# A change to a kernel

A Trainium2 kernel in raw Bass. Each change is traced through the code before it is run; then its result is given, and at the end why.

## The inputs

From the reference program:

~~~python
D_MODEL = 1024
BATCH = 1
SEQ = 1024
DEPTH = 1
HEAD_DIM = 64
N_SWA_HEADS = 8
N_SWA_KV = 2
WINDOW = 128
BLOCK = 128
N_DSA_HEADS = 4
N_IDX_HEADS = 4
IDX_DIM = 64
TOPK_MAX = 256
N_MEM_HEADS = 4
MEM_LEN = 256
N_BRANCH = 3
D_FF = 4 * D_MODEL
ROPE_THETA = 10000.0
EPS = 1e-6
SWA_WIDTH = N_SWA_HEADS * HEAD_DIM
SWA_KV_WIDTH = N_SWA_KV * HEAD_DIM
DSA_WIDTH = N_DSA_HEADS * HEAD_DIM
MEM_WIDTH = N_MEM_HEADS * HEAD_DIM
IN_SPLITS = (SWA_WIDTH, SWA_KV_WIDTH, SWA_KV_WIDTH,
             DSA_WIDTH, HEAD_DIM, HEAD_DIM,
             N_IDX_HEADS * IDX_DIM, IDX_DIM, N_IDX_HEADS,
             MEM_WIDTH, N_BRANCH * D_MODEL)
D_IN = sum(IN_SPLITS)
D_MIX = D_MODEL
D_MLSTM = D_MIX // 2
D_POOL = D_MIX - D_MLSTM
N_MLSTM_HEADS = 4
HEAD_DIM_2 = D_MLSTM // N_MLSTM_HEADS
POOL_WINDOWS = (2, 4, 8, 16)
N_POOL_GROUPS = len(POOL_WINDOWS)
POOL_GROUP_DIM = D_POOL // N_POOL_GROUPS
N_DIRS = 2
N_GATE_COLS = N_DIRS * 2 * N_MLSTM_HEADS
D_FF_2 = 4 * D_MODEL
CHUNK = 128
def setup_inputs(seed=0):
    out = dict(first_inputs(seed))
    for name, value in second_inputs(seed + 1).items():
        if name != "x":
            out[name + "_2"] = value
    return out
def setup_inputs(seed=0):
    import zlib
    import numpy as np
    out = dict(_drawn_inputs(seed))
    spreads = {}
    factors = {'g_mix': 5.251,
     'b_gate': 8.0,
     'sinks': 33.816,
     'g_mem': 8.0,
     'g_mlp': 2.777,
     'b_igate_2': 41.58,
     'g_head_2': 5.01}
    for name, (base, spread) in spreads.items():
        noise = np.random.default_rng([zlib.crc32(name.encode()), seed]).standard_normal(out[name].shape)
        drawn = base * np.exp(spread * noise) if base else spread * noise
        out[name] = __import__('jax').numpy.asarray(drawn.astype(out[name].dtype))
    for name, factor in factors.items():
        out[name] = (out[name] * factor).astype(out[name].dtype)
    return out
~~~

## The kernel

This version passes the check below. Parts that the changes do not touch are left out, as marked.

~~~python
import numpy as np
import concourse.bass as bass
from concourse import mybir
from contextlib import ExitStack
def build(nc, a, out):
    f32, f32r, i32 = mybir.dt.float32, mybir.dt.float32r, mybir.dt.int32
    ALU = mybir.AluOpType
    ACT = mybir.ActivationFunctionType
    AX = mybir.AxisListType
    ds = bass.ds
    P = 128
    S, D = 1024, 1024
    NT, KT = S // P, D // P
    HALF = 512
# ... lines 15 to 19 left out
    FC = 8
# ... lines 21 to 30 left out
    x1_d = nc.dram_tensor("x1_scratch", (P, NT, D), f32).ap()
    mod_d = nc.dram_tensor("mod_scratch", (24, 256), f32).ap()
    rows_d = nc.dram_tensor("rows_scratch", (2, 8, S), f32).ap()
    so_d = nc.dram_tensor("sig_o_scratch", (512, S), f32).ap()
    yh_d = nc.dram_tensor("yb_hi_scratch", (512, S), f32).ap()
    yl_d = nc.dram_tensor("yb_lo_scratch", (512, S), f32).ap()
    ctx = ExitStack()
    with ctx:
        BASE = (nc.sbuf_base + 31) // 32 * 32
        def at(name, shape, dt, offset):
            return nc.alloc_sbuf_tensor_at(name, shape, dt, offset=BASE + offset)
# ... lines 42 to 48 left out
        SLOT = 32768
        s0, s1, s2, s3 = [SLOT0 + i * SLOT for i in range(4)]
        MISC = SLOT0 + 4 * SLOT
# ... lines 52 to 54 left out
        mcur = [MISC]
# ... lines 56 to 88 left out
        hss = misc("hss", [P, 3, 32])
        nd = misc("nd", [P, 2, 4])
        smask = misc("smask", [P, 256])
        rowv = misc("rowv", [P, D])
        c_gmix, c_gmem, c_bgate, c_gmlp, c_gmix2, c_gffn2, c_ghead, c_pool, c_c = \
# ... lines 94 to 134 left out
        ptd = [at("dsa_probsT0", [P, 8, P], f32, s3), at("dsa_probsT1", [P, 8, P], f32, mcur[0] - 4096)]
        oT = [act_pair("oT0", s0), act_pair("oT1", s1)]
# ... lines 137 to 144 left out
        xs = at("xs", [P, NT, D], f32, s0)
        xn = at("xn", [P, NT, D], f32, s1)
        junk1 = at("junk1", [P, D], f32, s1 + 28672)
        junk2 = at("junk2", [P, D], f32, s3 + 28672)
        rowf = at("last_gain", [P, D], f32, s3 + 24576)
        h2 = [act_pair("h2_0", s2), act_pair("h2_1", s3)]
        hid = [(at(f"hid{h}_hi", [P, 4, HALF], f32r, s1 + h * 16384),
                at(f"hid{h}_lo", [P, 4, HALF], f32r, s1 + h * 16384 + 8192)) for h in range(2)]
        qhT = at("qhT", [P, 4, S], f32, s0)
        khT = at("khT", [P, 4, S], f32, s0 + 16384)
        vx = at("vx", [P, NT, 4, P + 1], f32, s1)
        PADDED = S + 16
        up = at("up", [P, PADDED], f32, s1 + 16544)
        tp = [at("pool_a", [P, PADDED], f32, s1 + 20704), at("pool_b", [P, PADDED], f32, s1 + 24864)]
        yb = [(at(f"yb{i}_hi", [P, 512], f32r, s1 + 20704 + 4160 * i),
               at(f"yb{i}_lo", [P, 512], f32r, s1 + 22752 + 4160 * i)) for i in range(2)]
        wp = at("wp", [P, 4, P], f32, s1 + 29536)
# ... lines 162 to 167 stand in the diff
        rrev = at("row_cm_rev", [8, S], f32, s2 + 24576)
        rtmp = at("row_tmp", [8, S], f32, s2 + 28672)
        hsum = [at("hsum0", [P, 4, 512], f32, s2 + 8192), at("hsum1", [P, 4, 512], f32, s3 + 8192)]
        Cx = at("Cx", [P, 2, 4, P + 1], f32, s1 + 16544)
        vw = at("vw", [P, 2, 4, P + 1], f32, s1 + 20704)
        Nx = at("Nx", [P, 2, 4, P + 1], f32, s1 + 24864)
        kn = [at(f"kn{c}", [P, 512], f32, (s2 if c < 4 else s3 + 16384) + 2048 * (c % 4)) for c in range(8)]
        Ew = at("Ew", [P, 2, 512], f32, s3 + 24576)
        ROWV = mcur[0] - 4096
# ... lines 177 to 179 left out
        qc = at("qcols", [P, 3, 8, 8], f32, ROWV + 512)
        bc = at("bcast", [P, 8, 17], f32, ROWV + 1280)
# ... lines 182 to 188 stand in the diff
        def sem(name):
            return ctx.enter_context(nc.semaphore(name))
        w_in = [sem(f"w_in{i}") for i in range(NRAW)]
        w_hi, w_lo = sem("w_hi"), sem("w_lo")
        group_done, group_free = sem("group_done"), sem("group_free")
        vec_in, mem_in, mask_made, ident_made, ifr_made = [sem(n) for n in
            ("vec_in", "mem_in", "mask_made", "ident_made", "ifr_made")]
        x_in = [sem(f"x_in{i}") for i in range(4)]
        n_ss, n_v, n_sq, n_rs, n_xn, n_tr, n_hi, n_lo = [sem("norm_" + n) for n in
            ("sums", "inv", "sqrt", "rstd", "xn", "tr", "hi", "lo")]
        pos_f, cols_tr, cols_ok, tab = sem("pos_f"), sem("cols_tr"), sem("cols_ok"), sem("tab")
        tab_r, tab_s = sem("tab_r"), sem("tab_s")
        r_ab, r_q, r_tr, r_ev, qm_raw = [sem(n) for n in ("rope_ab", "rope_q", "rope_tr", "rope_ev", "qm_raw")]
        kvm_ev = sem("kvm_ev")
        at_sc, at_s, at_mx, at_ex, at_p, at_tr, at_pt, at_pv, at_oh, at_ol = [sem("at_" + n) for n in
            ("sc", "s", "mx", "ex", "p", "tr", "pt", "pv", "oh", "ol")]
        at_od = [sem("at_od0"), sem("at_od1")]
        bg_ok = sem("bg_ok")
        ada_r, ada_t = sem("ada_rows"), sem("ada_tr")
        chain = sem("chain")
        is_sc, is_r, is_s = sem("isc_scores"), sem("isc_relu"), sem("isc_sum")
        g_sig, g_out = sem("gate_sig"), [sem("gate_out0"), sem("gate_out1")]
        d_sc, d_s, d_mx, d_ex, d_p, d_tr, d_pt, d_pv, d_oh, d_ol = [sem("dsa_" + n) for n in
            ("sc", "s", "mx", "ex", "p", "tr", "pt", "pv", "oh", "ol")]
        sel_done = sem("sel_done")
        ada_in, ada_mm, ada_e, ada_c, ada_ok = [sem("ada_in0"), sem("ada_in1")], sem("ada_mm"), sem("ada_e"), sem("ada_c"), sem("ada_ok")
        o_in = sem("o_in")
        row_in, x_gain, x_kept = sem("row_in"), sem("x_gain"), sem("x_kept")
        n_mod = sem("norm_mod")
        so_out = [sem("so_out0"), sem("so_out1")]
        wp_in, p_in, p_mix, p_mm, p_hi, p_lo, p_out = [sem("pool_" + n) for n in
            ("w", "in", "mix", "mm", "hi", "lo", "out")]
        gb_in, c_made, vx_one, l_g2, l_rev, l_tr, l_rows, l_e, l_l, l_mp, l_colt, l_colj, l_col, l_ec, l_ce = [
            sem("lstm_" + n) for n in ("gb", "const", "one", "g2", "rev", "tr", "rows", "e", "l", "mp", "colt", "colj",
                                       "col", "ec", "ce")]
        m_s, m_b, m_e, m_x, m_vw, m_sw, m_p1, m_p2, m_nf, m_h, m_p3, m_c = [sem("rec_" + n) for n in
            ("s", "b", "e", "x", "vw", "sw", "p1", "p2", "nf", "h", "p3", "c")]
# ... lines 226 to 233 stand in the diff
        st_in, st_m, st_s, st_hi, st_lo = [sem("st_in0"), sem("st_in1")], sem("st_m"), sem("st_s"), sem("st_hi"), sem("st_lo")
        xs_in, x_add = [sem("xs_in0"), sem("xs_in1")], sem("x_add")
        f_hi, f_lo, f_r, _ = sem("ff_hi"), sem("ff_lo"), sem("ff_relu"), None
# ... lines 237 to 242 left out
        C_PS, C_PD, C_OUT, C_FF = 11, 12, 13, 15
        GG, GP, GO, GF = 36, 84, 132, 148
        ISC = [(b, h) for b in range(2, NT) for h in range(4)]
        DSA = [(b, h) for b in range(NT) for h in range(4)]
        gstage = [at(f"gstage{i}", [P, 512], f32, mcur[0] - 4096 + 2048 * i) for i in range(2)]
        C_V, C_G, C_O, C_U, C_K, C_QH, C_OUT2, C_FF2 = 31, 32, 33, 34, 35, 36, 37, 39
        GV, GG2, GOO, GU, GQ, GO2, GF2 = 340, 348, 352, 360, 376, 384, 400
        MU = [(s_, d) for s_ in range(8) for d in range(2)]
        C_MEM, C_Q, C_KVQ, C_QM, C_IDX, C_GATE = 0, 1, 2, 3, 4, 5
        WIDTH = {C_QM: 256, C_IDX: 452, C_G: P}
        FIRST = [kpieces(a["w_mem_kv"][0], 0, 512), kpieces(w1, 0, 512), kpieces(w1, 512, 512),
                 kpieces(w1, 1476, 256), kpieces(w1, 1024, 452)]
        UNITS = [("swa", b, g) for b in range(NT) for g in range(2)] + [("mem", b, 0) for b in range(NT)]
# ... lines 256 to 258 left out
        def _(sp):
# ... lines 260 to 265 left out
            for j in range(4):
                sp.dma_start(xin[:, 2 * j:2 * j + 2, :], x_v[:, 2 * j:2 * j + 2, :]).then_inc(x_in[j], 16)
# ... lines 268 to 303 left out
            for n in range(16):
# ... lines 305 to 311 left out
                if n == 8:
                    sp.wait_ge(group_done, GP + 24)
                    for t in range(5):
                        sp.dma_start(xs[:, t, :], x_v[:, t, :]).then_inc(xs_in[0], 16)
# ... lines 316 to 319 left out
            for t in range(5, 8):
                sp.dma_start(xs[:, t, :], x_v[:, t, :]).then_inc(xs_in[1], 16)
            load_chunk(C_OUT + 1, kpieces(a["w_out"][0], 512, 512))
            def load_ff(c0, win, wout):
                with sp.Fori(0, FC) as i:
                    for p in range(8):
                        load_piece(2 * i + c0, p, win[p * P:(p + 1) * P, ds(i * 512, 512)])
                    for p in range(8):
                        load_piece(2 * i + c0 + 1, p, wout[ds(i * 512 + (p // 2) * P, P), (p % 2) * 512:(p % 2 + 1) * 512])
            load_ff(C_FF, a["w_mlp_in"][0], a["w_mlp_out"][0])
            win2 = a["w_in_2"][0]
            load_chunk(C_V, kpieces(win2, 1024, 512))
            for t in range(NT):
                sp.wait_ge(x_gain, t + 1)
                sp.dma_start(x1_d[:, t, :], xs[:, t, :]).then_inc(x_kept, 16)
            load_chunk(C_G, kpieces(win2, 2048, P))
# ... lines 336 to 343 left out
            load_chunk(C_QH, kpieces(win2, 0, 512))
            load_chunk(C_OUT2, kpieces(a["w_out_2"][0], 0, 512))
            sp.wait_ge(group_done, GO2)
# ... lines 347 to 349 left out
            load_chunk(C_OUT2 + 1, kpieces(a["w_out_2"][0], 512, 512))
            sp.wait_ge(m_h, 16)
            sp.wait_ge(p_out, 16 * 16)
# ... lines 353 to 370 stand in the diff
                sp.wait_ge(x_gain, 9 + t)
                sp.dma_start(o_v[:, t, :], xs[:, t, :]).then_inc(out_done, 16)
            sp.wait_ge(out_done, 16 * 8)
        @block.gpsimd
        def _(pool):
# ... lines 376 to 386 left out
            for i in range(32):
                f = float(np.power(np.float32(10000.0), -np.float32(i) / np.float32(32), dtype=np.float32))
                last = nc.gpsimd.memset(ifr[:, i:i + 1], f)
            last.then_inc(ifr_made, 1)
# ... lines 391 to 393 left out
            def rotate(o, h0, n, m, dup):
                for lo, op in ((0, ALU.subtract), (32, ALU.add)):
                    x = A[:, h0:h0 + n, lo:lo + 32]
                    y = B[:, h0:h0 + n, 32 - lo:64 - lo]
# ... lines 398 to 431 left out
            def split_lo(c, par):
                for p in range(8):
                    pool.wait_ge(w_hi, 8 * c + p + 1)
                    nc.gpsimd.tensor_tensor(W[par][1][:, p, :], raw[:, p % NRAW, :], W[par][0][:, p, :].bitcast(f32),
                                            ALU.subtract).then_inc(w_lo, 1)
# ... lines 437 to 442 left out
            pool.dma_start(brows[:, :], a["b_ada_2"][0].rearrange("(n c) -> n c", c=256)).then_inc(b_in, 16)
            pool.wait_ge(ada_r, 1)
            pool.dma_start(mod_d, mrows[:, :]).then_inc(mod_out, 16)
            for n in range(16):
                G = stage[n // 8][n % 2]
                pool.wait_ge(st_m, n + 1)
                nc.gpsimd.tensor_tensor(G[:, 0, :], G[:, 0, :], G[:, 1, :], ALU.add).then_inc(st_s, 1)
                pool.wait_ge(st_s, 2 * n + 1)
                nc.gpsimd.tensor_tensor(G[:, 0, :], G[:, 0, :], G[:, 2, :], ALU.add).then_inc(st_s, 1)
# ... lines 452 to 477 left out
            for g in range(4):
                for h in range(2):
                    pool.wait_ge(p_lo, 2 * g + h + 1)
                    for d, o in ((yh_d, yb[g % 2][0]), (yl_d, yb[g % 2][1])):
                        pool.dma_start(d[g * P:(g + 1) * P, h * HALF:(h + 1) * HALF], o[:, :].bitcast(f32)).then_inc(p_out, 16)
            pool.wait_ge(group_done, GO2)
# ... lines 484 to 493 left out
            for m, (s_, d) in enumerate(MU[:14]):
                if m >= 2:
                    pool.wait_ge(m_p3, m - 1)
                c = 7 * d + s_ * (1 - 2 * d)
                for h in range(4):
                    l = nc.gpsimd.tensor_scalar(vw[:, d, h, :], vx[:, c, h, :], ec[:, 1, s_, 4 * d + h:4 * d + h + 1],
# ... lines 500 to 505 stand in the diff
            row(rowv, mod_row(5))
            pool.wait_ge(group_done, GF2 + 24 * (FC - 1) + 8)
            row(rowf, a["g_final_2"].rearrange("(o n) -> o n", o=1))
        @block.scalar
        def _(act):
            A_ = nc.scalar.activation
            def split_hi(c, par, used):
                for p in range(8):
                    act.wait_ge(w_in[p % NRAW], 16 * (2 * c + p // NRAW + 1))
                    if p == 0 and used is not None:
                        act.wait_ge(group_done, used)
                    n = WIDTH.get(c, 512) if isinstance(c, int) else 512
                    A_(W[par][0][:, p, 0:n], raw[:, p % NRAW, 0:n], ACT.Copy).then_inc(w_hi, 1)
            def norm_sums(src, tiles, base, first, n0):
                for j, t in enumerate(tiles):
                    if n0 + j:
                        act.wait_ge(n_ss, n0 + j)
                    if first(j) is not None:
                        act.wait_ge(*first(j))
                    A_(junk[:, :], src[:, j, :], ACT.Square, accum_out=ss[:, base + j:base + j + 1]).then_inc(n_ss, 1)
            def norm_hi(n0, groups):
                for n, (dst, gain, w) in enumerate(groups):
                    act.wait_ge(n_tr, n0 + n + 1)
                    A_(dst, XB[(n0 + n) % 4][:, 0:w], ACT.Copy, scale=cols[:, gain:gain + 1]).then_inc(n_hi, 1)
            norm_sums(memx, range(2), 8, lambda j: (mem_in, 16) if j == 0 else None, 0)
            norm_sums(xin, range(8), 0, lambda j: (x_in[j // 2], 16) if j % 2 == 0 else None, 2)
# ... lines 532 to 561 left out
            def att_exp(u):
# ... lines 563 to 565 left out
                for i in range(4):
                    A_(pr[:, u % 3, i, 0:nk], pr[:, u % 3, i, 0:nk], ACT.Exp, bias=nm[:, u % 2, i:i + 1],
                       accum_out=rs[:, u % 2, i:i + 1])
# ... lines 569 to 643 left out
            def dsa_exp(u):
# ... lines 645 to 647 left out
                A_(pd[:, u % 3, 0:n], pd[:, u % 3, 0:n], ACT.Exp, bias=nm[:, 0, u % 3:u % 3 + 1],
                   accum_out=rs[:, 0, u % 3:u % 3 + 1]).then_inc(d_ex, 1)
# ... lines 650 to 669 left out
            for n in range(16):
                h, j = n // 8, n % 8
                if n == 15:
                    split_hi(C_OUT, 1, GO)
                act.wait_ge(st_s, 2 * n + 2)
                A_(mT[h][0][:, j, :], stage[h][n % 2][:, 0, :], ACT.Copy).then_inc(st_hi, 1)
            split_hi(C_OUT + 1, 0, GO)
            split_hi(C_FF, 1, GO + 8)
            def stats(j, h, junk, ready):
                for q in range(4):
                    t = 4 * h + q
                    act.wait_ge(*ready(t))
                    act.wait_ge(n_ss, 10 + 4 * j + q)
# ... lines 683 to 692 stand in the diff
                        act.wait_ge(group_done, i * 24 + (g0 + n + 1))
                        A_(x, x, ACT.Relu).then_inc(f_r, 1)
                        act.wait_ge(f_r, 2 * m + 1)
                        A_(x, x, ACT.Square).then_inc(f_r, 1)
                        act.wait_ge(f_r, 2 * m + 2)
# ... lines 698 to 713 stand in the diff
                    x = XB[(n0 + n) % 4][:, :]
                    act.wait_ge(n_tr, n0 + n + 1)
                    A_(x, x, ACT.Identity, scale=amod[:, a0 + k:a0 + k + 1], bias=modc[:, b0 + k:b0 + k + 1])\
                        .then_inc(n_mod, 1)
                    act.wait_ge(n_mod, m0 + n + 1)
                    A_(h2[h][0][:, k, :], x, ACT.Copy).then_inc(n_hi, 1)
            summed = lambda x0: lambda t: (x_add, x0 + 16 * (FC - 1) + 2 * t + 2)
            stats(2, 0, junk2, summed(8))
            stats(3, 0, junk2, lambda t: (x_gain, t + 1))
# ... lines 723 to 732 stand in the diff
            act.wait_ge(x_kept, 16 * 8)
            for n in range(4):
                act.wait_ge(group_done, GG2 + n + 1)
                A_(grow[:, 256 * n:256 * n + 256], bank[n][0:16, 0:256], ACT.Copy).then_inc(group_free, 1)
            split_hi(C_U, 0, GOO)
            for n in range(8):
# ... lines 739 to 744 left out
                act.dma_start(so_d[(n // 2) * P:(n // 2 + 1) * P, (n % 2) * 512:(n % 2 + 1) * 512], ogst[n % 2][:, :])\
# ... lines 746 to 751 left out
            split_hi(C_K, 1, GU)
            act.wait_ge(vx_one, 1)
            for g in range(4):
                for h in range(2):
                    act.wait_ge(group_done, GU + 4 * g + h + 1)
# ... lines 757 to 759 left out
                act.wait_ge(group_free, GU + 4 * g + 2)
# ... lines 761 to 763 left out
                    for b in range(2):
                        act.wait_ge(so_out[b], 16 * 4)
# ... lines 766 to 771 stand in the diff
                for h in range(2):
                    n = 2 * g + h
                    act.wait_ge(p_mm, n + 1)
                    if n:
                        act.wait_ge(p_out, 32 * n)
                    x = XB[n % 2][:, :]
# ... lines 778 to 784 stand in the diff
                A_(qhT[:, n // 2, (n % 2) * 512:(n % 2 + 1) * 512], bank[n % 4][:, :], ACT.Copy, scale=qscale)\
                    .then_inc(group_free, 1)
# ... lines 787 to 789 left out
            split_hi(C_OUT2 + 1, 0, GO2)
            def weights(m):
                s_, d = MU[m]
                act.wait_ge(m_e, m + 1)
                for h in range(4):
# ... lines 795 to 800 stand in the diff
                    weights(m + 1)
                act.wait_ge(m_p1, m + 1)
                if m >= 2:
                    act.wait_ge(m_h, m - 1)
# ... lines 805 to 816 stand in the diff
                A_(yT[n // 4][0][:, n % 4, :], yv[:, n % 2, :], ACT.Copy).then_inc(y_hi, 1)
# ... lines 818 to 826 stand in the diff
        def _(dve):
            tt, tsc, stt = nc.vector.tensor_tensor, nc.vector.tensor_scalar, nc.vector.scalar_tensor_tensor
# ... lines 829 to 833 left out
            def split_lo(c, par):
                for p in range(8):
                    n = WIDTH.get(c, 512) if isinstance(c, int) else 512
                    dve.wait_ge(w_hi, 8 * c + p + 1)
                    tt(W[par][1][:, p, 0:n], raw[:, p % NRAW, 0:n], W[par][0][:, p, 0:n].bitcast(f32),
                       ALU.subtract).then_inc(w_lo, 1)
            def norm_rstd(lo, hi, k):
                v, r, s = rst[:, 2, lo:hi], rst[:, 1, lo:hi], rst[:, 0, lo:hi]
                link(tsc(v, ss[:, lo:hi], 1.0 / D, EPS, ALU.mult, ALU.add))
# ... lines 843 to 846 left out
                link(tsc(r, r, -0.5, 1.5, ALU.mult, ALU.add))
                link(tt(s, s, r, ALU.mult))
            def norm_lo(n0, groups):
                for n, (hi, lo, gain, w) in enumerate(groups):
                    dve.wait_ge(n_hi, n0 + n + 1)
                    stt(lo, XB[(n0 + n) % 4][:, 0:w], cols[:, gain:gain + 1], hi.bitcast(f32), ALU.mult,
                        ALU.subtract).then_inc(n_lo, 1)
# ... lines 854 to 860 left out
            nc.vector.tensor_copy(posT[:, :], XB[0][:, P:P + NT]).then_inc(cols_ok, 1)
# ... lines 862 to 977 left out
            def count_from(bits, op=ALU.is_ge):
                for b in range(2, NT):
                    n = (b + 1) * P
                    count[0] += 1
                    tsc(cmpj[:, 0:n], isc[b][:, :], bits[:, b - 2:b - 1].bitcast(f32), None, op, ALU.add,
                        accum_out=cnt[:, b - 2:b - 1]).then_inc(chain, 1)
# ... lines 984 to 995 left out
            def step(base=None):
                c0 = count[0]
# ... lines 998 to 1019 left out
            def select(b):
                n, s_, t_ = (b + 1) * P, isc[b][:, :], thr[:, b - 2:b - 1].bitcast(f32)
# ... lines 1022 to 1025 left out
                stt(s_, s_, t_, rel[:, 0:n], ALU.is_le, ALU.subtract).then_inc(sel_done, 1)
                dve.wait_ge(sel_done, b - 1)
            def dsa_masked(u):
# ... lines 1029 to 1034 left out
                X = XB[2 * (u % 2)]
# ... lines 1036 to 1069 left out
            dve.wait_ge(b_in, 16)
            tt(mrows[:, :], bank[3][0:NPC, 0:256], brows[:, :], ALU.add).then_inc(ada_r, 1)
# ... lines 1072 to 1074 left out
            for n in range(16):
# ... lines 1076 to 1084 left out
                if n == 15:
                    dve.wait_ge(w_lo, 8 * (C_PD + 1))
                    split_lo(C_OUT, 1)
# ... lines 1088 to 1094 left out
            def half_rows(h):
                for t in range(4 * h, 4 * h + 4):
                    tsc(xn[:, t, :], xs[:, t, :], rst[:, 0, t:t + 1], None, ALU.mult).then_inc(n_xn, 1)
            for c in range(2):
                split_lo(C_OUT + 1 + c, c)
                for t in range(NT):
# ... lines 1101 to 1106 left out
                    x = xs[:, t, 512 * c:512 * c + 512]
                    tt(x, x, bank[g % 4][:, :], ALU.add).then_inc(group_free, 1)
                    if c == 1:
                        dve.wait_ge(group_free, g + 1)
                        dve.sem_inc(x_add, 1)
                        if t == 5:
# ... lines 1113 to 1129 stand in the diff
                        for m in range(2):
                            g = i * 24 + (g0 + 8 + 2 * t + m)
                            x = xs[:, t, 512 * m:512 * m + 512]
                            dve.wait_ge(group_done, g + 1)
                            dve.wait_ge(x_add, i * 16 + (x0 + 2 * t + m))
                            if k:
                                b = bank[(2 * t + m) % 4][:, :]
                                tt(b, b, rowv[:, 512 * m:512 * m + 512], ALU.mult).then_inc(gt_x, 1)
                                dve.wait_ge(gt_x, i * 16 + (17 + 2 * t + m))
                            tt(x, x, bank[(2 * t + m) % 4][:, :], ALU.add).then_inc(x_add, 1)
                            dve.wait_ge(x_add, i * 16 + (x0 + 2 * t + m + 1))
# ... lines 1141 to 1150 stand in the diff
                dve.wait_ge(x_gain, g0 + t + 1)
            def first_half_gained(j, rows, g0, gain):
                def behind(t):
                    if t == 4:
                        half_rstd(j, 0)
                        dve.wait_ge(row_in, 16 * rows)
                        gained(0, g0, gain)
                    elif t == 5:
                        gained(1, g0, gain)
                        gained(2, g0, gain)
# ... lines 1161 to 1167 stand in the diff
                    dve.wait_ge(n_hi, n0 + n + 1)
                    tt(h2[h][1][:, k, :], XB[(n0 + n) % 4][:, :], h2[h][0][:, k, :].bitcast(f32), ALU.subtract)\
                        .then_inc(n_lo, 1)
            for i, (g, sc) in enumerate(((c_gmix2, 8), (c_gffn2, 32))):
                link(tsc(amod[:, 8 * i:8 * i + 8], modc[:, sc:sc + 8], 1.0, None, ALU.add))
                link(tt(amod[:, 8 * i:8 * i + 8], amod[:, 8 * i:8 * i + 8], cols[:, g:g + 8], ALU.mult))
# ... lines 1174 to 1182 stand in the diff
            link(nc.vector.memset(gsel[:, :, :], 0.0))
            for i in range(2):
                for d in range(2):
                    l = nc.vector.tensor_copy(gsel[:, 2 * i + d, 4 * d:4 * d + 4], ident[0:16, 8 * d + 4 * i:8 * d + 4 * i + 4])
            l.then_inc(l_g2, 1)
            for c in (C_G, C_O, C_U):
                split_lo(c, c % 2)
# ... lines 1190 to 1192 left out
            for h in range(2):
                hsl = slice(512 * h, 512 * h + 512)
                tsc(rg[:, hsl], XB[h][0:8, :], gbias[:, 0:1], None, ALU.add)
                l = tsc(rbb[:, hsl], XB[2 + h][0:8, :], gbias[:, 1:2], None, ALU.add)
# ... lines 1197 to 1200 left out
            for s_ in range(8):
                x = rbb[:, s_ * P:(s_ + 1) * P]
                l = nc.vector.tensor_tensor_scan(x, x, zero[0:8, 0:1].broadcast_to([8, P]), 0.0, ALU.add, ALU.add)
# ... lines 1204 to 1206 left out
            for s_ in range(8):
                x, e = rg[:, s_ * P:(s_ + 1) * P], (s_ + 1) * P
# ... lines 1209 to 1223 left out
            link(tt(ec[:, 2, :, :], qc[:, 1, :, :], qc[:, 2, :, :], ALU.add))
            link(tsc(ec[:, 2, :, :], ec[:, 2, :, :], -1.0, None, ALU.mult))
            tt(ec[:, 3, :, :], mp, cl, ALU.subtract).then_inc(l_ce, 1)
            for g in range(4):
# ... lines 1228 to 1232 left out
                for e in range(g + 1):
# ... lines 1234 to 1237 left out
                    link(tt(dst[:, lo_:hi_], src[:, lo_ + s0_:hi_ + s0_], src[:, lo_ + s1_:hi_ + s1_], ALU.add))
                    src = dst
                for t in range(win // 2):
                    x = src[:, 8 + t:9 + t]
                    link(tsc(x, x, win / (win // 2 + t), None, ALU.mult))
                    if t:
                        x = src[:, 8 + S - t:9 + S - t]
# ... lines 1245 to 1255 stand in the diff
            dve.wait_ge(c_made, 8)
            def masked(m):
                s_, d = MU[m]
# ... lines 1259 to 1261 left out
                tt(Ew[:, d, :].rearrange("p (h t) -> p h t", h=4), bank[1][:, :].rearrange("p (h t) -> p h t", h=4),
                   dmask[:, d:d + 1, :].broadcast_to([P, 4, P]), ALU.add).then_inc(m_e, 1)
            def weighted(m):
                s_, d = MU[m]
# ... lines 1266 to 1270 left out
            for m, (s_, d) in enumerate(MU):
                c = 7 * d + s_ * (1 - 2 * d)
                if m < 15:
                    masked(m + 1)
                if m < 14:
# ... lines 1276 to 1279 left out
                    for h in range(4):
                        l = stt(Cx[:, d, h, :], Cx[:, d, h, :], ec[:, 3, s_, 4 * d + h:4 * d + h + 1],
                                bank[6 + h // 2][:, (h % 2) * 129:(h % 2 + 1) * 129], ALU.mult, ALU.add)
# ... lines 1283 to 1287 left out
                if m:
                    dve.wait_ge(m_h, m)
                for h in range(4):
                    l = stt(Nx[:, d, h, :], bank[4 + h // 2][:, (h % 2) * 129:(h % 2 + 1) * 129],
                            ec[:, 0, s_, 4 * d + h:4 * d + h + 1], Nx[:, d, h, :], ALU.mult, ALU.add)
# ... lines 1293 to 1295 left out
                link(tt(nd[:, d, :], nd[:, d, :], ec[:, 2, s_, 4 * d:4 * d + 4], ALU.max))
                link(nc.vector.reciprocal(nd[:, d, :], nd[:, d, :]))
                for h in range(4):
                    o = hsum[c // 4][:, c % 4, h * P:(h + 1) * P]
                    if s_ < 4:
                        l = tsc(o, Nx[:, d, h, 0:P], nd[:, d, h:h + 1], None, ALU.mult)
# ... lines 1302 to 1312 stand in the diff
            dve.wait_ge(y_rt, 1)
            link(tt(r_, q_, q_, ALU.mult))
            link(tt(r_, r_, v_, ALU.mult))
            link(tsc(r_, r_, -0.5, 1.5, ALU.mult, ALU.add))
            link(tt(q_, q_, r_, ALU.mult))
            for t in range(NT):
                x = hsum[t // 4][:, t % 4, :].rearrange("p (h e) -> p h e", h=4)
                tt(x, x, hss[:, 0, 4 * t:4 * t + 4].unsqueeze(2).broadcast_to([P, 4, P]), ALU.mult).then_inc(y_n, 2)
            for n in range(8):
                dve.wait_ge(y_tr, n + 1)
                dve.wait_ge(y_sg[n % 2], 16 * (n // 2 + 1))
                if n >= 2:
                    dve.wait_ge(y_lo, n - 1)
                stt(yv[:, n % 2, :], XB[n % 4][:, :], cols[:, c_ghead + n % 4:c_ghead + n % 4 + 1], sg[:, n % 2, :],
                    ALU.mult, ALU.mult).then_inc(y_v2, 1)
                dve.wait_ge(y_hi, n + 1)
# ... lines 1329 to 1341 stand in the diff
                    tt(x, x, b, ALU.add).then_inc(x_add, 1)
                    dve.wait_ge(x_add, 136 + 8 * c + t + 1)
                    dve.sem_inc(group_free, 1)
                    if c == 1 and t == 5:
# ... lines 1346 to 1356 stand in the diff
        @block.tensor
        def _(pe):
            mm = nc.tensor.matmul
            def product(out, pairs):
                n = len(pairs)
                for i, ((lh, ll), (rh, rl)) in enumerate(pairs):
                    mm(out, lh, rh, start=(i == 0), stop=False)
                    mm(out, lh, rl, start=False, stop=False)
                    last = mm(out, ll, rh, start=False, stop=(i == n - 1))
                return last
# ... lines 1367 to 1372 left out
            def transposes(n0, groups, first):
                for n, tiles in enumerate(groups):
                    if n0 + n >= 4:
                        pe.wait_ge(n_lo, n0 + n - 3)
                    if first(n):
                        pe.wait_ge(*first(n))
                    for j, src in enumerate(tiles):
                        l = nc.tensor.transpose(XB[(n0 + n) % 4][:, j * P:(j + 1) * P], src, ident[:, :])
# ... lines 1381 to 1384 left out
            nc.tensor.transpose(XB[0][:, P:P + NT], posf[:, :], ident[0:NT, 0:NT]).then_inc(cols_tr, 1)
# ... lines 1386 to 1591 left out
            def norm_transposes(n0, x0, h):
                transposes(n0 + 8 * h, [[xn[:, 4 * h + j, k * P:(k + 1) * P] for j in range(4)] for k in range(8)],
                           lambda n: (n_xn, x0 + 4 * (h + 1)) if n == 0 else None)
                pe.wait_ge(n_lo, n0 + 8 * h + 8)
            def ff(c0, g0, k, n0, x0):
                pa, pb = c0 % 2, 1 - c0 % 2
                def chunk(i, first):
                    chunk_ready(2 * i + c0)
                    for n in range(8):
                        h, f = n // 4, n % 4
                        if first and n == 4:
                            norm_transposes(n0, x0, 1)
                        group(i * 24 + (g0 + n), n % 4, 512,
                              [((W[pa][0][:, q, f * P:(f + 1) * P], W[pa][1][:, q, f * P:(f + 1) * P]),
                                (h2[h][0][:, q, :], h2[h][1][:, q, :])) for q in range(8)])
                    chunk_ready(2 * i + (c0 + 1))
                    for t in range(NT):
                        h, q = t // 4, (t % 4) * P
                        if t % 4 == 0:
                            pe.wait_ge(f_lo, i * 8 + (8 * FC * k + 4 * (h + 1)))
                        for m in range(2):
                            group(i * 24 + (g0 + 8 + 2 * t + m), (2 * t + m) % 4, 512,
                                  [((hid[h][0][:, f, q:q + P], hid[h][1][:, f, q:q + P]),
                                    (W[pb][0][:, 2 * f + m, :], W[pb][1][:, 2 * f + m, :])) for f in range(4)])
                norm_transposes(n0, x0, 0)
                chunk(0, True)
                with pe.Fori(1, FC) as i:
                    chunk(i, False)
# ... lines 1620 to 1630 left out
            def by_token(c, g0, width, act_, second_half=None):
                par = c % 2
                chunk_ready(c)
                for t in range(NT):
                    if t == 4 and second_half:
                        second_half()
                    group(g0 + t, t % 4, width, [(tok(act_, k, t), (W[par][0][:, k, 0:width], W[par][1][:, k, 0:width]))
                                                 for k in range(8)])
# ... lines 1639 to 1697 left out
            pe.wait_ge(group_free, GO2)
# ... lines 1699 to 1701 left out
            def exponents(m):
                s_, d = MU[m]
# ... lines 1704 to 1711 left out
            def scores(m):
                s_, d = MU[m]
# ... lines 1714 to 1752 left out
            for n in range(8):
                pe.wait_ge(y_n, 8 * (n // 4 + 1))
                if n >= 4:
                    pe.wait_ge(y_v2, n - 3)
                for j in range(4):
# ... lines 1758 to 1766 stand in the diff
        "w_proj_dsa", "w_proj_mem", "w_out", "g_mlp", "w_mlp_in", "w_mlp_out", "g_final", "c_2", "w_ada_2",
        "b_ada_2", "g_mix_2", "w_in_2", "b_igate_2", "b_fgate_2", "g_head_2", "w_pool_2", "pool_scale_2",
# ... lines 1769 to 1782 left out
~~~

## The check

Each version is built for the chip and then run in the instruction-level simulator with its race detector on. The run must end, and the outputs must be finite and agree with the reference within bounds. A version can fail by a data race, a semaphore race, a deadlock, NaN or inf, wrong values, a read of memory that it has not written, or a refusal by the build. The simulator fills memory that was never written with NaN and refuses most reads of bytes that still belong to an earlier tile.

## Change 1, to the kernel above

~~~diff
--- before.py
+++ after.py
@@ -162,6 +162,7 @@
         rg, rbb, rcm, rrev0, rtmp0 = [at("row_" + n, [8, S], f32, s0 + 4096 * i)
                                       for i, n in enumerate(("g", "b", "cm", "cm_rev0", "tmp0"))]
         ogst = [at(f"ogate_stage{i}", [P, 512], f32, s0 + 20480 + 2048 * i) for i in range(2)]
+        hjunk = at("head_junk", [P, P], f32, mcur[0] - 4096 + 3072)
         grow = at("gate_rows", [16, S], f32, s0 + 28672)
         gsel = at("gate_sel", [16, 4, 8], f32, mcur[0] - 4096 + 2848)
         sel8a = at("sel8a", [8, 8, P], f32, s0 + 24576)
@@ -182,7 +183,6 @@
         ec = at("ecols", [P, 4, 8, 8], f32, ROWV + 1824)
         sg = at("sg", [P, 2, 512], f32, s1 + 16544)
         yv = at("yv", [P, 2, 512], f32, s1 + 20640)
-        sqj = at("sqj", [P, 2, 512], f32, s1 + 24736)
         yT = [act_pair("yT0", s2), act_pair("yT1", s3)]
         bank = [ctx.enter_context(nc.psum_tensor(f"bank{i}", [P, 512], f32)) for i in range(8)]
         XB = bank[4:]
@@ -226,8 +226,9 @@
         m_nx = sem("rec_nx")
         rows_out, rows_in = sem("rows_out"), sem("rows_in")
         k_tr, k_n = sem("keys_tr"), sem("keys_n")
-        y_sq, y_v, y_rt, y_n, y_tr, y_v2, y_hi, y_lo, yb_in, x2_in = [sem("y_" + n) for n in
-            ("sq", "v", "rt", "n", "tr", "v2", "hi", "lo", "b_in", "x_in")]
+        y_sq, y_v, y_rt, y_n, y_tr, y_v2, y_hi, y_lo = [sem("y_" + n) for n in
+            ("sq", "v", "rt", "n", "tr", "v2", "hi", "lo")]
+        yb_in, x2_in = [[sem(f"{n}{i}") for i in range(2)] for n in ("yb_in", "x2_in")]
         y_sg = [sem("y_sg0"), sem("y_sg1")]
         gt_x, b_in, mod_out = sem("gt_x"), sem("mod_bias_in"), sem("mod_out")
         out_done = sem("out_done")
@@ -353,18 +354,19 @@
             sp.wait_ge(so_out[0], 16 * 4)
             sp.wait_ge(so_out[1], 16 * 4)
             sp.wait_ge(x_kept, 16 * 8)
-            sp.dma_start(xs[:, :, :], x1_d).then_inc(x2_in, 16)
             for n in range(8):
+                h = n // 4
                 if n >= 2:
                     sp.wait_ge(y_v2, n - 1)
-                sp.dma_start(sg[:, n % 2, :], so_d[(n % 4) * P:(n % 4 + 1) * P, (n // 4) * HALF:(n // 4 + 1) * HALF])\
+                sp.dma_start(sg[:, n % 2, :], so_d[(n % 4) * P:(n % 4 + 1) * P, h * HALF:(h + 1) * HALF])\
                     .then_inc(y_sg[n % 2], 16)
-            sp.wait_ge(y_n, 16)
-            sp.wait_ge(y_tr, 8)
-            for h in range(2):
-                for o, d in zip(yT[h], (yh_d, yl_d)):
-                    sp.dma_start(o[:, 4:8, :].bitcast(f32), d[:, h * HALF:(h + 1) * HALF]
-                                 .rearrange("(k p) q -> p k q", p=P)).then_inc(yb_in, 16)
+                if n in (5, 7):
+                    h = (n - 5) // 2
+                    sp.wait_ge(y_tr, 4 * h + 4)
+                    for o, d in zip(yT[h], (yh_d, yl_d)):
+                        sp.dma_start(o[:, 4:8, :].bitcast(f32), d[:, h * HALF:(h + 1) * HALF]
+                                     .rearrange("(k p) q -> p k q", p=P)).then_inc(yb_in[h], 16)
+                    sp.dma_start(xs[:, 4 * h:4 * h + 4, :], x1_d[:, 4 * h:4 * h + 4, :]).then_inc(x2_in[h], 16)
             load_ff(C_FF2, a["w_ff1_2"][0], a["w_ff2_2"][0])
             o_v = out[0].rearrange("(t p) d -> p t d", p=P)
             for t in range(NT):
@@ -500,6 +502,7 @@
                                                 None, ALU.mult)
                 l.then_inc(m_vw, 1)
             pool.wait_ge(m_h, 16)
+            pool.wait_ge(y_sq, 32)
             pool.wait_ge(mod_out, 16)
             row(rowv, mod_row(2))
             pool.wait_ge(x_add, 152)
@@ -683,10 +686,9 @@
                     A_(junk[:, :], xs[:, t, :], ACT.Square, accum_out=ss[:, t:t + 1]).then_inc(n_ss, 1)
                 act.wait_ge(n_v, 3 + j)
                 A_(rst[:, 0, 4 * h:4 * h + 4], rst[:, 1, 4 * h:4 * h + 4], ACT.Sqrt).then_inc(n_sq, 1)
-            def ff(c0, g0, k):
-                def chunk(i, last):
-                    split_hi(2 * i + (c0 + 1), 1 - c0 % 2, i * 24 + g0)
-                    for n in range(8):
+            def ff(c0, g0, k, second_half):
+                def hidden(i, n0):
+                    for n in range(n0, n0 + 4):
                         h, f = n // 4, n % 4
                         x = bank[n % 4][:, :]
                         m = i * 8 + (8 * FC * k + n)
@@ -698,16 +700,27 @@
                         if f == 0:
                             act.wait_ge(group_done, i * 24 + (g0 - 8 + 8 * h))
                         A_(hid[h][0][:, f, :], x, ACT.Copy).then_inc(f_hi, 1)
+                def chunk(i, last):
+                    split_hi(2 * i + (c0 + 1), 1 - c0 % 2, i * 24 + g0)
+                    hidden(i, 0)
+                    hidden(i, 4)
                     if not last:
                         split_hi(2 * i + (c0 + 2), c0 % 2, i * 24 + (g0 + 8))
-                with act.Fori(0, FC - k) as i:
+                hidden(0, 0)
+                second_half()
+                split_hi(c0 + 1, 1 - c0 % 2, g0)
+                hidden(0, 4)
+                split_hi(c0 + 2, c0 % 2, g0 + 8)
+                with act.Fori(1, FC - k) as i:
                     chunk(i, False)
                 if k:
                     chunk(FC - 1, True)
             for h in range(2):
                 stats(h, h, junk1, lambda t: (x_add, 1 + t))
-            norm_hi(24, [(h2[h][0][:, k, :], c_gmlp + k, 512) for h in range(2) for k in range(8)])
-            ff(C_FF, GF, 0)
+            def norm2_hi(h):
+                norm_hi(24 + 8 * h, [(h2[h][0][:, k, :], c_gmlp + k, 512) for k in range(8)])
+            norm2_hi(0)
+            ff(C_FF, GF, 0, lambda: norm2_hi(1))
             def norm_mod_hi(n0, m0, a0, b0, half):
                 for n in range(8 * half, 8 * half + 8):
                     h, k = n // 8, n % 8
@@ -723,10 +736,11 @@
             stats(4, 1, junk2, summed(8))
             norm_mod_hi(40, 0, 0, 0, 0)
             stats(5, 1, junk2, lambda t: (x_gain, t + 1))
-            norm_mod_hi(40, 0, 0, 0, 1)
             qscale = float(np.float32(P ** -0.5))
-            split_hi(C_G, 0, GV)
             for n in range(8):
+                if n == 4:
+                    norm_mod_hi(40, 0, 0, 0, 1)
+                    split_hi(C_G, 0, GV)
                 act.wait_ge(group_done, GV + n + 1)
                 A_(vx[:, n, :, 0:P], bank[n % 4][:, :].rearrange("p (h e) -> p h e", e=P), ACT.Copy).then_inc(group_free, 1)
             split_hi(C_O, 1, GG2)
@@ -766,6 +780,8 @@
                 for h in range(2):
                     act.wait_ge(group_done, GU + 4 * g + 2 + h + 1)
                     A_(khT[:, g, h * 512:(h + 1) * 512], bank[2 + h][:, :], ACT.Copy).then_inc(group_free, 1)
+                if g == 3:
+                    split_hi(C_QH, 0, GU + 14)
                 if g == 0:
                     act.wait_ge(l_ce, 1)
                     A_(ec[:, :, :, :], ec[:, :, :, :], ACT.Exp).then_inc(l_ec, 1)
@@ -778,7 +794,6 @@
                     A_(x, x, ACT.Copy, scale=cols[:, c_pool + g:c_pool + g + 1]).then_inc(p_hi, 1)
                     act.wait_ge(p_hi, 2 * n + 1)
                     A_(yb[g % 2][0][:, :], x, ACT.Copy).then_inc(p_hi, 1)
-            split_hi(C_QH, 0, GU + 14)
             split_hi(C_OUT2, 1, GQ)
             for n in range(8):
                 act.wait_ge(group_done, GQ + n + 1)
@@ -795,6 +810,16 @@
                     x = Ew[:, d, h * P:(h + 1) * P]
                     l = A_(x, x, ACT.Exp, bias=qc[:, 0, s_, 4 * d + h:4 * d + h + 1])
                 l.then_inc(m_x, 1)
+            def head_squares(m):
+                s_, d = MU[m]
+                c = 7 * d + s_ * (1 - 2 * d)
+                act.wait_ge(m_h, m + 1)
+                for h in range(4):
+                    n = 4 * (m - 8) + h
+                    if n:
+                        act.wait_ge(y_sq, n)
+                    A_(hjunk[:, :], hsum[c // 4][:, c % 4, h * P:(h + 1) * P], ACT.Square,
+                       accum_out=hss[:, 2, 4 * c + h:4 * c + h + 1]).then_inc(y_sq, 1)
             weights(0)
             for m, (s_, d) in enumerate(MU):
                 if m < 15:
@@ -805,12 +830,10 @@
                 for j in range(2):
                     l = A_(Nx[:, d, 2 * j:2 * j + 2, :], bank[2 + j][:, 0:258].rearrange("p (h e) -> p h e", h=2), ACT.Copy)
                 l.then_inc(m_nx, 1)
-            act.wait_ge(m_h, 16)
-            for t in range(NT):
-                if t >= 2:
-                    act.wait_ge(y_v, t - 1)
-                A_(sqj[:, t % 2, :], hsum[t // 4][:, t % 4, :], ACT.Square).then_inc(y_sq, 1)
-            act.wait_ge(y_v, 9)
+                if m > 8:
+                    head_squares(m - 1)
+            head_squares(15)
+            act.wait_ge(y_v, 1)
             A_(hss[:, 0, :], hss[:, 1, :], ACT.Sqrt).then_inc(y_rt, 1)
             for n in range(8):
                 act.wait_ge(y_v2, n + 1)
@@ -818,9 +841,8 @@
             split_hi(C_FF2, 1, GO2 + 8)
             for h in range(2):
                 stats(6 + h, h, junk1, lambda t: (x_add, 136 + 8 + 1 + t))
-            for h in range(2):
-                norm_mod_hi(56, 16, 8, 24, h)
-            ff(C_FF2, GF2, 1)
+            norm_mod_hi(56, 16, 8, 24, 0)
+            ff(C_FF2, GF2, 1, lambda: norm_mod_hi(56, 16, 8, 24, 1))
             for h in range(2):
                 stats(8 + h, h, junk2, summed(152))
         @block.vector
@@ -1113,17 +1135,23 @@
                             half_rstd(0, 0)
                             half_rows(0)
             half_rstd(1, 1)
-            half_rows(1)
-            def ff(c0, g0, k, x0, behind):
-                def chunk(i, last):
-                    split_lo(2 * i + (c0 + 1), 1 - c0 % 2)
-                    for n in range(8):
+            def ff(c0, g0, k, x0, behind, second_half):
+                def hidden(i, n0):
+                    for n in range(n0, n0 + 4):
                         h, f = n // 4, n % 4
                         dve.wait_ge(f_hi, i * 8 + (8 * FC * k + n + 1))
                         tt(hid[h][1][:, f, :], bank[n % 4][:, :], hid[h][0][:, f, :].bitcast(f32), ALU.subtract)\
                             .then_inc(f_lo, 1)
                         dve.wait_ge(f_lo, i * 8 + (8 * FC * k + n + 1))
                         dve.sem_inc(group_free, 1)
+                def chunk(i, last, first=False):
+                    if first:
+                        hidden(i, 0)
+                        second_half()
+                    split_lo(2 * i + (c0 + 1), 1 - c0 % 2)
+                    if not first:
+                        hidden(i, 0)
+                    hidden(i, 4)
                     if not (last and k):
                         split_lo(2 * i + (c0 + 2), c0 % 2)
                     for t in range(NT):
@@ -1141,10 +1169,14 @@
                             dve.sem_inc(group_free, 1)
                         if last:
                             behind(t)
-                with dve.Fori(0, FC - 1) as i:
+                chunk(0, False, True)
+                with dve.Fori(1, FC - 1) as i:
                     chunk(i, False)
                 chunk(FC - 1, True)
-            norm_lo(24, [(h2[h][0][:, k, :], h2[h][1][:, k, :], c_gmlp + k, 512) for h in range(2) for k in range(8)])
+            def norm2_lo(h):
+                norm_lo(24 + 8 * h, [(h2[h][0][:, k, :], h2[h][1][:, k, :], c_gmlp + k, 512) for k in range(8)])
+            norm2_lo(0)
+            half_rows(1)
             def gained(t, g0, gain):
                 link(tsc(xs[:, t, :], xs[:, t, :], rst[:, 0, t:t + 1], None, ALU.mult))
                 tt(xs[:, t, :], xs[:, t, :], gain[:, :], ALU.mult).then_inc(x_gain, 1)
@@ -1161,7 +1193,7 @@
                     elif t == 6:
                         gained(3, g0, gain)
                 return behind
-            ff(C_FF, GF, 0, 8, first_half_gained(2, 1, 0, rowv))
+            ff(C_FF, GF, 0, 8, first_half_gained(2, 1, 0, rowv), lambda: norm2_lo(1))
             def norm_mod_lo(n0, half):
                 for n in range(8 * half, 8 * half + 8):
                     h, k = n // 8, n % 8
@@ -1174,9 +1206,9 @@
             half_rstd(3, 0)
             half_rows(0)
             half_rstd(4, 1)
+            norm_mod_lo(40, 0)
             for t in range(4, 8):
                 gained(t, 0, rowv)
-            norm_mod_lo(40, 0)
             half_rstd(5, 1)
             half_rows(1)
             norm_mod_lo(40, 1)
@@ -1245,11 +1277,12 @@
                         link(tsc(x, x, win / (win // 2 + t), None, ALU.mult))
                 stt(tp[(g + 1) % 2][:, 8:8 + S], src[:, 8:8 + S], 1.0 / win, up[:, 8:8 + S], ALU.mult, ALU.subtract)\
                     .then_inc(p_mix, 1)
+                if g == 3:
+                    split_lo(C_QH, 0)
                 for h in range(2):
                     m = 2 * g + h
                     dve.wait_ge(p_hi, 2 * m + 2)
                     tt(yb[g % 2][1][:, :], XB[m % 2][:, :], yb[g % 2][0][:, :].bitcast(f32), ALU.subtract).then_inc(p_lo, 1)
-            split_lo(C_QH, 0)
             split_lo(C_OUT2, 1)
             split_lo(C_OUT2 + 1, 0)
             dve.wait_ge(l_ec, 1)
@@ -1302,11 +1335,7 @@
                     else:
                         l = stt(o, Nx[:, d, h, 0:P], nd[:, d, h:h + 1], o, ALU.mult, ALU.add)
                 l.then_inc(m_h, 1)
-            for t in range(NT):
-                dve.wait_ge(y_sq, t + 1)
-                nc.vector.tensor_reduce(out=hss[:, 2, 4 * t:4 * t + 4], in_=sqj[:, t % 2, :].rearrange("p (h e) -> p h e", h=4),
-                                        axis=AX.X, op=ALU.add).then_inc(y_v, 1)
-            dve.wait_ge(y_v, 8)
+            dve.wait_ge(y_sq, 32)
             v_, r_, q_ = hss[:, 2, :], hss[:, 1, :], hss[:, 0, :]
             link(tsc(v_, v_, 1.0 / P, EPS, ALU.mult, ALU.add))
             nc.vector.reciprocal(r_, v_).then_inc(y_v, 1)
@@ -1329,13 +1358,14 @@
                 tt(yT[n // 4][1][:, n % 4, :], yv[:, n % 2, :], yT[n // 4][0][:, n % 4, :].bitcast(f32), ALU.subtract)\
                     .then_inc(y_lo, 1)
             dve.wait_ge(row_in, 16 * 2)
-            dve.wait_ge(x2_in, 16)
             for c in range(2):
                 if c == 1:
                     split_lo(C_FF2, 1)
                 for t in range(NT):
                     g = GO2 + 8 * c + t
                     dve.wait_ge(group_done, g + 1)
+                    if c == 0 and t % 4 == 0:
+                        dve.wait_ge(x2_in[t // 4], 16)
                     x, b = xs[:, t, 512 * c:512 * c + 512], bank[g % 4][:, :]
                     tt(b, b, rowv[:, 512 * c:512 * c + 512], ALU.mult).then_inc(gt_x, 1)
                     dve.wait_ge(gt_x, 8 * c + t + 1)
@@ -1346,11 +1376,10 @@
                         half_rstd(6, 0)
                         half_rows(0)
             half_rstd(7, 1)
+            norm_mod_lo(56, 0)
             half_rows(1)
-            norm_mod_lo(56, 0)
-            norm_mod_lo(56, 1)
             dve.wait_ge(row_in, 16 * 3)
-            ff(C_FF2, GF2, 1, 152, first_half_gained(8, 4, 8, rowf))
+            ff(C_FF2, GF2, 1, 152, first_half_gained(8, 4, 8, rowf), lambda: norm_mod_lo(56, 1))
             half_rstd(9, 1)
             for t in range(4, 8):
                 gained(t, 8, rowf)
@@ -1758,9 +1787,11 @@
                     l = nc.tensor.transpose(XB[n % 4][:, j * P:(j + 1) * P], hsum[n // 4][:, j, (n % 4) * P:(n % 4 + 1) * P],
                                             ident[:, :])
                 l.then_inc(y_tr, 1)
-            pe.wait_ge(y_lo, 8)
-            pe.wait_ge(yb_in, 16 * 4)
-            by_token(C_OUT2, GO2, 512, yT)
+            def y_half(h):
+                pe.wait_ge(y_lo, 4 * h + 4)
+                pe.wait_ge(yb_in[h], 32)
+            y_half(0)
+            by_token(C_OUT2, GO2, 512, yT, lambda: y_half(1))
             by_token(C_OUT2 + 1, GO2 + 8, 512, yT)
             ff(C_FF2, GF2, 1, 56, 26)
 _INS = ["x", "mem", "positions", "g_mix", "w_in", "b_gate", "sinks", "g_mem", "w_mem_kv", "w_proj_swa",
~~~

### Trace

1. Hunks in order.
- Buffers: `hjunk` [P,P] f32 (512 B) at ROWV+3072 added; `sqj` removed.
- Semaphores: `yb_in`, `x2_in` become pairs.
- SP: `yb` and `xs` loads split by half inside the `sg` loop.
- Pool: extra `y_sq` 32 wait before reloading `rowv`.
- ACT `ff`: first chunk peeled with `second_half()`; norm 2 split; V loop takes the second norm half and `split_hi(C_G)` at n==4; `split_hi(C_QH)` moves to g==3; `head_squares` replaces the squares through `sqj`.
- DVE: matching `ff`; `norm2_lo` halves; `norm_mod_lo(40, 0)` before `gained`; `split_lo(C_QH)` moves; tensor_reduce removed; `x2_in` waits moved into the loop; norm 56 reordered.
- PE: `y_half` passed to `by_token`.

2. `hjunk` bytes. `ec` is ROWV+1824 plus 4*8*8*4 = 1024, ending at 2848. `gsel` is 4*8*4 = 128, ending at 2976. `hjunk` covers 3072..3584, clear of `qc` (512..1280), `bc` (1280..1824), `ec` and `gsel`. Lines 177-179 and the home of `dmask` are left out, so a tensor there cannot be excluded; nothing printed lies in those bytes. `rowv` itself was last read by `gained` on DVE, long before `m_h` 9. The reload waits `y_sq` 32, which is every `hjunk` write. This closes against the printed buffers only.

3. Does `head_squares` see final `hsum`? m=8 is (s=4,d=0), c=4. Chunk 4 was first written at (s=3,d=1), m=7, and is summed at m=8. m=9 is (4,1), c=3, first written at m=6. m=15 is (7,1), c=0, first written at m=0. Each chunk is final at its m≥8 visit, and `act.wait_ge(m_h, m + 1)` covers it. Calls are m-1 = 8..14 inside, 15 after: 8*4 = 32 increments. Each of them waits `y_sq` n before overwriting `hjunk`, so consecutive writes have completed in order. The accumulators `hss[:, 2, 4c+h]` are each written once, 32 columns, as DVE reads after `y_sq` 32.

4. Can `head_squares(m-1)` stall the recurrence? At ACT trip m=9 it waits `m_h` 9, the end of DVE trip 8. ACT has already run `weights(10)`, which waited `m_e` 11; that comes from `masked(10)` in DVE trip 9, after `m_h` 9. At m=15 it needs `m_h` 15; DVE trip 14 needs `m_nx` 15, issued by ACT in trip 14. No cycle. DVE trip 15 then needs `m_nx` 16, issued ahead of `head_squares(14)`.

5. `y_v` numbers. The eight reduce increments are gone; the reciprocal gives 1, and ACT waits `y_v` 1 before Sqrt over `hss[:, 1]`. DVE waits `y_rt` 1 next. The in-place scaling of `hsum` follows, after all squares. Consistent.

6. SP halves. n=5: waits `y_v2` 4, loads `sg`, h=0, waits `y_tr` 4. The destination `yT[0]` hi k=4..7 is s2+8192..16384, exactly `hsum0`. Transposes n=0..3 read `hsum[0]`, so `y_tr` 4 ends its readers. The lo part is s2+24576..32768, `rrev` and `rtmp`, done much earlier. n=7: h=1, `y_tr` 8 frees `hsum1`; lo is s3+24576, `Ew`, finished before. Transpose n=7 needs `y_v2` 4, which needs only `sg` loads already issued. `sg` 6 waits `y_v2` 5, reachable without either half's DMA. No hang.

7. `xs` reload goes to s0, over `qhT` and `khT`; `m_h` 16 precedes. Two DMAs per `yb_in[h]` and the wait is 32, the full count of both. The Trainium skill says only a full count proves a DMA landed, and one that mixes in-flight buffers can mislead; per-half semaphores with full counts satisfy that. DVE waits `x2_in[0]` at c=0,t=0 and `x2_in[1]` at t=4; c=1 is later in the same queue.

8. PE `y_half(0)`: `y_lo` 4 and `yb_in[0]` 32, then groups t=0..3 on `yT[0]`, banks 0..3. At t=4 `y_half(1)` waits `y_lo` 8. All eight transposes were issued before, and DVE finishes its y loop before the out loop, so it does not wait for these groups. Transposes used banks 4..7. No crossing.

9. First `ff` chunk, mlp one. PE (printed): groups 0..3, then `norm_transposes(n0, x0, 1)`, then 4..7. ACT: `norm2_hi(0)`, `hidden(0,0)` on `group_done` 149..152, `norm2_hi(1)`, `split_hi(16, 0, 148)`, `hidden(0,4)`, `split_hi(17, 1, 156)`. DVE: `norm2_lo(0)`, `half_rows(1)`, `hidden(0,0)`, `norm2_lo(1)`, `split_lo(16)`, `hidden(0,4)`, `split_lo(17)`. PE's second transposes need `n_xn` from `half_rows(1)` and `n_lo` 29.., both ahead. They finish with `n_lo` 40, given after DVE's `hidden(0,0)`, whose `f_hi` comes from groups 0..3. Acyclic, and chunk order agrees.

10. Does `hid` overwrite live `xn`? Both begin at s1. `hid[0]` is s1..16384, tiles 0..3, already transposed before group 0. `hid[1]` is tiles 4..7, written in `hidden(0,4)`, after `norm2_hi(1)` and `group_done` 153, later than the transposes on PE. DVE's `half_rows(1)` writes tiles 4..7 while ACT may write `hid[0]`: disjoint. `junk1` is tile 7; `half_rows(1)` follows `half_rstd(1, 1)`, which follows those squares. The loop ranges `Fori(1, FC - k)` plus `if k: chunk(FC - 1, True)` (ACT) and `Fori(1, FC - 1)` plus chunk 7 (DVE) cover 1..7 for both k.

11. V loop. Copies n=0..3 fill `vx` s1..s1+8256, tiles 0..2 of `xn`, transposed in half 0. n=4..7 reach 16512, just into tile 4 at 16384, but come after `norm_mod_hi(40, 0, 0, 0, 1)`, which waits `n_tr` 56. Would ACT now wait for V group 0 while PE waits for the second half first? The call for `C_V` is in lines left out; the printed `by_token` has `if t == 4 and second_half`, a parameter that no other printed call used before this change. That order matches n==4. If `C_V` did not pass it, ACT and PE would deadlock; the page cannot settle it further. `split_hi(C_G, 0, 340)`: DVE reaches `split_lo(C_G)` after `norm_mod_lo(40, 1)` and the `gsel` work, with no need of V copies n=4..7.

12. `norm_mod_lo(40, 0)` before `gained(4..7)`: it needs `n_hi` 48, from ACT after stats(4), whose `n_v` DVE gave in `half_rstd(4, 1)`. stats(5) then waits `x_gain` 5..8. `junk2` lies in `h2[1]` lo, written only in half 1. SP's C_G load waits `x_gain` 8, given by then.

13. `C_QH` at g==3: `GU + 14` covers the last U group (index 13), freeing W[0]. ACT has copied `up` before, so DVE reaches `p_mix` 4 and then `split_lo`; ACT's `p_mm` wait follows the split. Both order C_QH before C_OUT2.

14. FF2: `half_rows(1)` writes s1+16384 up, over `sg` and `yv`, both finished at `y_lo` 8. `n_mod` bases 16+8.. continue in order. `row_in` 48 precedes `ff`. Same cycle check as step 9.

15. No printed line yields a fault. The riskiest access is `hjunk` inside `rowv`, closed on the pool side by `pool.wait_ge(y_sq, 32)`; the remaining doubts are an unseen tensor at ROWV+3072 and the unseen V call, the latter a hang. The forecast is a pass.

Verdict before the run: it passes the check (chance of passing: 83 in 100).

### Result

The version passed the check.

## Why change 1 passed

A near version failed with a data race:

~~~text
RaceCondition: Single-core race (core 0)
WRITE(rowv_82) without proper synchronization with prior op WRITE(head_junk_181) which is Activation instruction #1326, but this WRITE is only synchronized with Activation instructions through #1321. The current op is SDMA packets on SWDGE queue 0 (qPoolDynamic) engines 0,1,2,3,4,5,6,7,8,9,10,11,12,13,14,15 (#69 on engine 0).
Prior Instruction I-4000 : ACT Activation wait:S[y_sq]>=28 out=[dt.float32@head_junk_181_set:[[128, 128], [1, 128]], dt.float32@hss_79_set+64:[[96, 128], [1, 1]]] in=[dt.float32@hsum0_187_set:[[2048, 128], [1, 128]], 0, 1, 0] func=ActivationFunctionType.Square  update:S[y_sq]++1
[cut]
~~~

From that version to this one:

~~~diff
--- before.py
+++ after.py
@@ -503,4 +503,5 @@
                 l.then_inc(m_vw, 1)
             pool.wait_ge(m_h, 16)
+            pool.wait_ge(y_sq, 32)
             pool.wait_ge(mod_out, 16)
             row(rowv, mod_row(2))
~~~

The easiest place to break is `hjunk`. It sits at `mcur[0] - 4096 + 3072` with 512 bytes, inside the 4096 bytes from `ROWV`, where Pool's DMA `row(rowv, mod_row(2))` later lands.

ACT writes `hjunk` 32 times, eight visits of four. The last four come from `head_squares(15)`, which starts only after `act.wait_ge(m_h, m + 1)` reaches 16. Pool's older wait, `pool.wait_ge(m_h, 16)`, opens at that same moment. DVE raised that count after waiting for `m_nx` 16, so it proves ACT only through its last copy into `Nx`, not the squares behind it.

The near version lacks `pool.wait_ge(y_sq, 32)`. Its message pairs the write of `rowv_82` with the write of `head_junk_181`. The prior op waits `y_sq` 28, so it is the first square of `head_squares(15)`. ACT is known only through #1321 while that op is #1326; the gap likely holds the four squares of `head_squares(14)`.

`y_sq` rises by one per square, so 32 means that all the squares have completed. The rule comes from the message and the code: a DMA that overwrites a buffer that compute instructions used must be synchronized with the completion of those uses, here by the wait for `y_sq` 32.

The `sqj` that the change removes lay at `s1 + 24736`, outside `rowv`, so the older wait sufficed for that reload.

On a chip. No chip run of this version is shown, and a pass in the simulator leaves that open.

The trace in hindsight. The forecast was right. Step 2 decided it, with step 15 naming `pool.wait_ge(y_sq, 32)`; step 3's 32 squares recount correctly.

Step 2 has one false claim: "nothing printed lies in those bytes". `gstage1` covers 2048..4096 of the same region and `dsa_probsT1` all 4096 bytes, so both contain 3072..3584. Their order against `hjunk` was not traced.

Steps 2 and 11 rested on left-out lines: a possible tensor at `ROWV` plus 3072, and whether the `C_V` call interleaves its second half. Step 6 relied on the unseen `act_pair` layout. The pass settles for the simulator that none of these races or hangs.

To carry over. When scratch is placed inside a buffer that a later DMA refills, check that the DMA is ordered after the completion of the last scratch access, since a semaphore that merely lets that access start does not order it.
